# A change to a kernel

A Trainium2 kernel in Tile. Each change is traced through the code before it is run; then its result is given, and at the end why.

## The inputs

From the reference program:

~~~python
D_MODEL = 1024
BATCH = 1
SEQ = 256
DEPTH = 1
MEM_LEN = 256
EPS = 1e-6
LRU_WIDTH = 512
LRU_BLOCKS = 8
LRU_BLOCK = LRU_WIDTH // LRU_BLOCKS
CONV_WIDTH = 4
LRU_C = 8.0
MLA_HEADS = 8
QK_NOPE = 64
QK_ROPE = 32
QK_HEAD = QK_NOPE + QK_ROPE
V_DIM = 64
Q_LORA = 256
KV_LORA = 128
MLA_WIDTH = MLA_HEADS * V_DIM
ROPE_THETA = 10000.0
Q_BLOCK = 128
MIX_WIDTH = LRU_WIDTH + MLA_WIDTH
OFF_Y = LRU_WIDTH
OFF_CQ = 2 * LRU_WIDTH
OFF_CKV = OFF_CQ + Q_LORA
OFF_KR = OFF_CKV + KV_LORA
IN_COLS = OFF_KR + QK_ROPE
MEM_HEADS = 4
MEM_HEAD_DIM = 128
MEM_WIDTH = MEM_HEADS * MEM_HEAD_DIM
D_FF = 2816
FFN_CONV = 3
DEPTH_2 = 2
HEAD_DIM = 64
N_ATTN_HEADS = D_MODEL // HEAD_DIM
N_DIFF_HEADS = N_ATTN_HEADS // 4
DIL_GROUPS = ((128, 1), (512, 4), (2048, 16))
HEADS_PER_DIL = (N_ATTN_HEADS - N_DIFF_HEADS) // len(DIL_GROUPS)
N_DIL_HEADS = HEADS_PER_DIL * len(DIL_GROUPS)
DIL_WIDTH = N_DIL_HEADS * HEAD_DIM
DIFF_QK_DIM = HEAD_DIM // 2
DIFF_V_WIDTH = N_DIFF_HEADS * HEAD_DIM
def setup_inputs(seed=0):
    out = dict(first_inputs(seed))
    for name, value in second_inputs(seed + 1).items():
        if name != "x":
            out[name + "_2"] = value
    return out
def setup_inputs(seed=0):
    import zlib
    import numpy as np
    out = dict(_drawn_inputs(seed))
    spreads = {}
    factors = {'lru_b_a': 8.0,
     'lru_b_i': 8.0,
     'mem_attn_norm': 6.776,
     'mem_norm': 3.802,
     'mem_q_norm': 3.429,
     'mem_k_norm': 3.421,
     'ffn_conv_b': 3.707,
     'attn_norm_2': 2.848,
     'dil_q_gain_2': 8.0,
     'dil_k_gain_2': 8.0,
     'diff_q_gain_2': 8.0,
     'diff_k_gain_2': 5.434,
     'diff_lambda_q2_2': 6.539,
     'diff_lambda_k2_2': 2.824,
     'diff_out_gain_2': 24.886,
     'hgrn_norm_2': 33.785,
     'hgrn_out_gain_2': 109.476,
     'ffn_norm_2': 8.0,
     'moe_norm_2': 7.232}
    for name, (base, spread) in spreads.items():
        noise = np.random.default_rng([zlib.crc32(name.encode()), seed]).standard_normal(out[name].shape)
        drawn = base * np.exp(spread * noise) if base else spread * noise
        out[name] = __import__('jax').numpy.asarray(drawn.astype(out[name].dtype))
    for name, factor in factors.items():
        out[name] = (out[name] * factor).astype(out[name].dtype)
    return out
~~~

## The kernel

This version passes the check below. Parts that the changes do not touch are left out, as marked.

~~~python
from contextlib import ExitStack
import re
import numpy as np
import concourse.bass as bass
import concourse.tile as tile
from concourse import mybir
from concourse._compat import with_exitstack
F32 = mybir.dt.float32
F32R = mybir.dt.float32r
I32 = mybir.dt.int32
AF = mybir.ActivationFunctionType
ALU = mybir.AluOpType
AX = mybir.AxisListType
P = 128
T = 256
D = 1024
KD = D // P
# ... lines 18 to 38 left out
    at, out = 0, {}
    for name, w in widths:
        out[name] = (at, w)
        at += w
    return out, at
_PP = [
    ("attn_norm", 8), ("conv_w", 32), ("conv_b", 8), ("b_a", 8), ("b_i", 8), ("lam", 8),
    ("qa", 2), ("kva", 1), ("lru_on", 4), ("mem_attn_norm", 8), ("mem_norm", 8), ("memq", 1),
    ("ffn_norm", 8), ("fcw", 132), ("fcb", 44), ("attn_norm_2", 8), ("dilq", 1), ("dilk", 1),
    ("diffq", 1), ("diffk", 1), ("diffo", 1), ("ffn_norm_2", 8), ("hgrn_norm", 8), ("lb", 16),
    ("hgo", 1), ("mlaq", 32), ("mlak", 32), ("mlaqn", 1), ("mlakn", 1), ("mlao", 4), ("memk", 1), ("lams", 128),
    ("wr", 64), ("moe_g", 8),
]
_PPO, _PPN = _offsets(_PP)
_PP1 = _PPO["lru_on"][0]
_CC = [
    ("ident", 128), ("blk64", 128), ("blk32", 128), ("blkc64", 2), ("blkc32", 4), ("inv", 16),
    ("tri", 128), ("hmask", 128), ("reset", 256), ("iota1", 128), ("tri8", 64),
# ... lines 57 to 65 stand in the diff
s7 t6 ho1 t7 m2 ho9 o6 o7 | ho5 ho12 ho13 m3 ho14 ho2 sv ho6 sg ho10 ho3 a0 ho7 ho11 sv n0 a1 n1 x0 a2 ho15 n2 a3
pm x1 lg0 h0 x2 x3 h1 lg1 lg2 n3 lg3 h2 h3 tabm l0 rk l1 pl l2 ps sg oh l3 ga0 ga1 ga2 ga3"""
ORDER2 = """q0 q0 q0 k0 q3 n k0 q0 q3 lam sp q3 k0 k3 k3 k0 q3 k1 k3 k3 s3 s0 k1 k1 s1 q1 f0 k1 q1 s2 f1 q1 k2 s12 f2 k2 s13 q1
f3 k2 q2 f12 s14 q2 s15 f13 v0 s4 q2 s5 k2 f14 v0 s6 v1 q2 f4 v1 s7 s10 f6 s9 s8 v2 s11 f5 v2 f15 v3 v3 f11 vo0 f9
sh f8 f7 vo1 w13 f10 w15 w9 w12 w10 w14 w8 w11 w1 w0 w2 w6 w7 d0 w4 w5 d1 md0 w3 md1 g0 g1 g3 mq0 mr0 mr1 g2 mq1 O3
O1 O0 O2"""
OTHER = """af1 af2 af3 af4 af7 cv01 cv30 kT10 ka0 ka1 km1 kr0 kr1 me0 me1 me2 me3 mf0 qT00 qT04 qT10 qb1 va0 vm1"""
@with_exitstack
def tile_net(ctx, tc, A, out):
    nc = tc.nc
    V, S, G, PE = nc.vector, nc.scalar, nc.gpsimd, nc.tensor
    cpool = ctx.enter_context(tc.tile_pool(name="cst", bufs=1))
    rpool = ctx.enter_context(tc.tile_pool(name="res", bufs=1))
    wpool = ctx.enter_context(tc.tile_pool(name="wts", bufs=1))
    psum = ctx.enter_context(tc.tile_pool(name="psum", bufs=4, space=bass.MemoryType.PSUM))
    uid = [0]
    def nm(s):
        uid[0] += 1
        return f"{s}_{uid[0]}"
    def bank(tag="mm"):
        return psum.tile([P, 512], F32, tag=tag, name=nm(tag))
    xT = rpool.tile([P, KD, T], F32, tag="xT", name="xT")
    xin = A["xT"].rearrange("p (k t) -> p k t", k=KD)
# ... lines 89 to 91 left out
    def pv(name):
        o, w = _PPO[name]
        return pp[:, o:o + w]
# ... lines 95 to 97 left out
    ident = cv("ident")
# ... lines 99 to 129 left out
    def split(raw, hi, lo, eng=V):
        S.copy(hi, raw)
        eng.tensor_tensor(lo, raw, hi.bitcast(F32), op=ALU.subtract)
# ... lines 133 to 140 left out
        pool, tags, bufs = spot
        return [pool.tile([P, width], dtype, tag=t, bufs=bufs, name=nm(t)) for t in tags]
    def fetch(ap):
        raw, = place("raw", UC, F32)
# ... lines 145 to 148 left out
        raw = fetch(ap) if raw is None else raw
# ... lines 150 to 156 left out
    def mm3(o, w, wsl, x, xsl, start, stop):
        wh, wl = w
        xh, xl = x
        PE.matmul(o, lhsT=wh[wsl], rhs=xh[xsl], start=start, stop=False, skip_group_check=True)
        PE.matmul(o, lhsT=wl[wsl], rhs=xh[xsl], start=False, stop=False, skip_group_check=True)
        PE.matmul(o, lhsT=wh[wsl], rhs=xl[xsl], start=False, stop=stop, skip_group_check=True)
    def rsq(o, i, scale=1.0, post=None):
        act(o, i, AF.Ln, bias=eps, scale=scale)
        act(o, o, AF.Exp, scale=-0.5)
    def rsqrt(o, i, tmp, scale=1.0, t2=None):
# ... lines 167 to 171 left out
        V.tensor_scalar(x, i, scale, EPS, op0=ALU.mult, op1=ALU.add)
        V.tensor_scalar(o.bitcast(I32), x.bitcast(I32), 1, None, op0=ALU.logical_shift_right)
# ... lines 174 to 178 left out
    def spread(pool, r, tag="dg"):
        dg = pool.tile([P, 4, P] if tag == "pT" else [P, 2, P], F32, tag=tag, bufs=1 if tag == "dg" else 2, name=nm("dg"))
        o = bank()
        for t in range(2):
            V.tensor_scalar(dg[:, t, :], ident, r[:, t:t + 1], None, op0=ALU.mult)
# ... lines 184 to 192 left out
    def scaled(o, i, g, key, eng):
        if pick(key, eng) is S:
            S.activation(o, i, AF.Identity, scale=g)
        else:
            V.tensor_scalar(o, i, g, None, op0=ALU.mult)
    def flip(dst, srcs, rows, eng):
        b = bank()
        for j, s in enumerate(srcs):
            PE.transpose(b[:rows, j * P:(j + 1) * P], s, ident)
# ... lines 202 to 207 left out
    def squares(pool, src, tag="a8"):
        sq = pool.tile([P, KD, T], F32, tag=tag, name=nm("sq"))
        for k in range(0, KD, 2):
            S.activation(sq[:, k:k + 2, :], src[:, k:k + 2, :], AF.Square)
# ... lines 212 to 224 left out
    def gained(pool, src, gain, nb=KD, tag="a8"):
        hi = pool.tile([P, nb, T], F32R, tag=tag if tag == "a8" else "xgh", name=nm("xgh"))
        lo = pool.tile([P, nb, T], F32R, tag=tag if tag == "a8" else "xgl", name=nm("xgl"))
        for k in range(nb):
            S.activation(hi[:, k, :], src[:, k, :], AF.Identity, scale=gain[:, k:k + 1])
# ... lines 230 to 232 left out
    def proj(w, x, o):
        for k in range(KD):
            c = k * P
            mm3(o, w, (slice(None), slice(c, c + P)), x, (slice(None), k, slice(None)),
                k == 0, k == KD - 1)
# ... lines 238 to 241 left out
    def proj2_part(w, x, o, j, part, late=4):
        for k in (range(KD - late), range(KD - late, KD))[part]:
            mm3(o[:, j * T:(j + 1) * T], w[j], (slice(None), slice(k * P, (k + 1) * P)), x,
                (slice(None), k, slice(None)), k == 0 and j == 0, k == KD - 1)
# ... lines 246 to 250 left out
    def proj_k(w, x, k, acc, first, last):
        for f in range(8):
            c = f * P
            mm3(acc[f // 2][:, (f % 2) * T:(f % 2 + 1) * T], w, (slice(None), slice(c, c + P)),
                x, (slice(None), k, slice(None)), first and f % 2 == 0, last)
    def finish(w, xs, acc):
        for i in range(4):
            for j in range(2):
                x, k = xs[j]
                for f in (2 * i, 2 * i + 1):
                    c = f * P
                    mm3(acc[i][:, (f % 2) * T:(f % 2 + 1) * T], w[j], (slice(None), slice(c, c + P)),
# ... lines 263 to 268 left out
    px = ctx.enter_context(tc.tile_pool(name="px", bufs=1))
    S1 = ExitStack()
    pa = S1.enter_context(tc.tile_pool(name="pa", bufs=7))
# ... lines 272 to 277 left out
    xg = gained(px, xT, pv("attn_norm"), tag="xg")
    st = pa.tile([P, 96], F32, name="st", bufs=1)
    def pair(u, x, raw=None):
# ... lines 281 to 288 left out
    _, xr0 = pair(A["w_in"][1], xg, raw0)
# ... lines 290 to 294 left out
    _, xr1 = pair(A["w_in"][2], xg)
# ... lines 296 to 308 left out
    V.tensor_scalar(trn, trn, MAGIC, None, op0=ALU.add)
# ... lines 310 to 319 left out
    S.activation(z, pv("lam"), AF.Abs)
    act(z, z, AF.Exp, scale=-1.0)
    V.tensor_scalar(z2, z, 2.0, None, op0=ALU.add)
    V.reciprocal(z2, z2)
    V.tensor_tensor(z, z, z2, op=ALU.mult)
    V.tensor_tensor(z2, z, z, op=ALU.mult)
    V.tensor_scalar(sp, z2, 1.0 / 17, 1.0 / 15, op0=ALU.mult, op1=ALU.add)
    for d in (13, 11, 9, 7, 5, 3, 1):
        V.tensor_tensor(sp, sp, z2, op=ALU.mult)
        V.tensor_scalar(sp, sp, 1.0 / d, None, op0=ALU.add)
    V.scalar_tensor_tensor(sp, sp, 2.0, z, op0=ALU.mult, op1=ALU.mult)
    V.tensor_scalar(z, pv("lam"), -1.0, 0.0, op0=ALU.mult, op1=ALU.max)
    V.tensor_tensor(sp, sp, z, op=ALU.add)
    pos4, neg4 = lamp[:, 1, :], lamp[:, 2, :]
    V.tensor_scalar(pos4, sp, 4.0, None, op0=ALU.mult)
    V.tensor_scalar(neg4, sp, -4.0, None, op0=ALU.mult)
    hba, hbi = st[:, 64:72], st[:, 72:80]
    V.tensor_scalar(hba, pv("b_a"), 0.5, None, op0=ALU.mult)
    V.tensor_scalar(hbi, pv("b_i"), 0.5, None, op0=ALU.mult)
# ... lines 339 to 341 left out
    proj(w[0], xg, cqb[:, 0:T])
# ... lines 343 to 346 left out
    proj(w[1], xg, cqb[:, T:2 * T])
    sqc = pa.tile([P, 3, T], F32, tag="b3", bufs=5, name="sqc")
    S.activation(sqc[:, 0:2, :], cqp3, AF.Square)
    cq = pa.tile([P, 3, T], F32, tag="b3", bufs=5, name="cq")
    for b in range(2):
        S.activation(cq[:, b, :], cqp3[:, b, :], AF.Identity, scale=pv("qa")[:, b:b + 1])
# ... lines 353 to 359 left out
    def conv(b):
        for d in range(2):
            cw = lambda k: pv("conv_w")[:, (d * 4 + k) * 4 + b:(d * 4 + k) * 4 + b + 1]
            o, o0 = xc[:, b, d, :], 3 * d
            if pick(f"cv{b}{d}", S) is S:
                S.activation(o, xr[:, b, o0:o0 + T], AF.Identity, bias=pv("conv_b")[:, d * 4 + b:d * 4 + b + 1], scale=cw(0))
            else:
                V.tensor_scalar(o, xr[:, b, o0:o0 + T], cw(0), pv("conv_b")[:, d * 4 + b:d * 4 + b + 1],
# ... lines 368 to 370 left out
    def gate(b):
# ... lines 372 to 376 left out
        for d in range(2):
            c = d * 4 + b
            act(ga[:, b, d, :], gb[0][:, d * T:(d + 1) * T], AF.Tanh, bias=hba[:, c:c + 1], scale=0.5)
            act(gi[:, b, d, :], gb[1][:, d * T:(d + 1) * T], AF.Tanh, bias=hbi[:, c:c + 1], scale=0.5)
        for d in range(2):
            c = d * 4 + b
            act(la[:, b, d, :], ga[:, b, d, :], AF.Tanh, bias=pos4[:, c:c + 1], scale=pos4[:, c:c + 1])
# ... lines 384 to 387 left out
    def latent(t):
        tok = slice(t * P, (t + 1) * P)
        qn = pa.tile([P, 8, 96], F32, tag="b3", bufs=5, name=nm("qn"))
        kn = pa.tile([P, 8, 96], F32, tag="b3", bufs=5, name=nm("kn"))
        scr = pa.tile([P, 768], F32, tag="b3", bufs=5, name=nm("scr"))
# ... lines 393 to 395 left out
        for o, c0, n in ((qa, 0, 512), (qb, 512, 256)):
            for k in range(2):
                PE.matmul(o[:, :n], lhsT=cq[:, k, tok], rhs=uw["q"][:, k * 768 + c0:k * 768 + c0 + n],
# ... lines 399 to 403 left out
        for o, c0 in ((ka, 0), (va, 512)):
            PE.matmul(o, lhsT=cq[:, 2, tok], rhs=uw["kv"][:, c0:c0 + 512], start=True, stop=True)
        scaled(kn[:, :, 0:64], ka.rearrange("p (h d) -> p h d", h=8), scl[:, 2 + t:3 + t], f"ka{t}", S)
        scaled(vn[:, t, :], va, scl[:, 2 + t:3 + t], f"va{t}", S)
        S.activation(scr, qf, AF.Square)
        V.tensor_reduce(hs[:, t, 3, :], scr.rearrange("p (h d) -> p h d", h=8), axis=AX.X, op=ALU.add)
        k64 = scr[:, 0:512].rearrange("p (h d) -> p h d", h=8)
        S.activation(k64, kn[:, :, 0:64], AF.Square)
# ... lines 412 to 419 left out
        V.tensor_tensor(qn[:, :, 64:96], qn[:, :, 64:96], pv("mlaq")[:, None, :].to_broadcast([P, 8, 32]), op=ALU.mult)
# ... lines 421 to 428 left out
        V.tensor_tensor(kr[:, t, :], kr[:, t, :], pv("mlak"), op=ALU.mult)
        r1 = scr[:, 512:576].rearrange("p (a d) -> p a d", a=4)
        V.tensor_tensor(r1[:, 0], kr[:, t, 0:16], cs[:, t, 0, :], op=ALU.mult)
        V.tensor_tensor(r1[:, 1], kr[:, t, 16:32], cs[:, t, 1, :], op=ALU.mult)
        V.tensor_tensor(r1[:, 2], kr[:, t, 0:16], cs[:, t, 1, :], op=ALU.mult)
        V.tensor_tensor(r1[:, 3], kr[:, t, 16:32], cs[:, t, 0, :], op=ALU.mult)
        V.tensor_tensor(kr[:, t, 0:16], r1[:, 0], r1[:, 1], op=ALU.subtract)
        V.tensor_tensor(kr[:, t, 16:32], r1[:, 2], r1[:, 3], op=ALU.add)
# ... lines 437 to 441 left out
    V.tensor_tensor(gqk, pv("mlaqn"), pv("mlakn"), op=ALU.mult)
    qT = pa.tile([96, 8, T], F32, tag="a8", name="qT")
    kT = pa.tile([96, 8, T], F32, tag="a8", name="kT")
    def qk_flips(t):
        tok = slice(t * P, (t + 1) * P)
        for h in range(0, 8, 4):
            b = bank()
            for j in range(4):
                PE.transpose(b[:96, j * P:(j + 1) * P], kns[t][:, h + j, :], ident)
            scaled(kT[:, h:h + 4, tok], b[:96].rearrange("p (n t) -> p n t", n=4), gqk[:96], f"kT{t}{h}", S)
            flip(qT[:, h:h + 4, tok], [qns[t][:, h + j, :] for j in range(4)], 96, pick(f"qT{t}{h}", V))
    rx2 = st[:, 2:4]
    scl, scs_ = st[:, 4:8], st[:, 8:12]
    kr = pa.tile([P, 2, 32], F32, name="kr", bufs=1)
    uw = {}
    def gelu(i):
        y = pair(A["w_in"][3 + i], xg)[1]
# ... lines 459 to 477 stand in the diff
        small2 = bank("acc")
        for t in range(2):
            for k in range(2):
                PE.matmul(small2[:, t:t + 1], lhsT=sqc[:, k, t * P:(t + 1) * P], rhs=ones[:, 0:1],
                          start=k == 0, stop=k == 1)
        for t in range(2):
            PE.matmul(small2[:, 2 + t:3 + t], lhsT=sqc[:, 2, t * P:(t + 1) * P], rhs=ones[:, 0:1],
                      start=True, stop=True)
        V.tensor_tensor(rx2, rx, rx, op=ALU.mult)
        V.scalar_tensor_tensor(scs_[:, 0:2], small2[:, 0:2], 1.0 / 256, rx2, op0=ALU.mult, op1=ALU.mult)
        V.scalar_tensor_tensor(scs_[:, 2:4], small2[:, 2:4], 1.0 / 128, rx2, op0=ALU.mult, op1=ALU.mult)
        rsqrt(scl, scs_, st[:, 84:92])
        V.tensor_tensor(scl[:, 0:2], scl[:, 0:2], rx, op=ALU.mult)
        V.tensor_tensor(scl[:, 2:4], scl[:, 2:4], rx, op=ALU.mult)
    def low_weights():
# ... lines 493 to 496 left out
    def mem_part(what, u):
        if u == 0:
            mkv[what] = [bank("acc") for _ in range(2)]
        w = unit(A["w_mem_kv"][2 * what + u])
        for i in range(4):
            k = 4 * u + i
            for t in range(2):
                mm3(mkv[what][t], mp["mg"], (slice(None), k, slice(t * P, (t + 1) * P)), w[i // 2],
                    (slice(None), slice(i % 2 * 512, (i % 2 + 1) * 512)), k == 0, k == KD - 1)
    def mem_mean():
        small3 = bank()
        mean_tok(small3, mp["sqm"])
        rsqrt(rm, small3[:, 0:2], st[:, 40:44])
    vm = pa.tile([P, 2, 512], F32, tag="b4", bufs=4, name="vm")
    kTm = pa.tile([P, 4, T], F32, tag="b4", bufs=4, name="kTm")
    hm = pa.tile([P, 2, 2, 4], F32, name="hm", bufs=1)
# ... lines 513 to 519 stand in the diff
            S.activation(ks[:, 0:512], km, AF.Square)
            V.tensor_reduce(hm[:, 1, t, :], ks[:, 0:512].rearrange("p (h d) -> p h d", h=4), axis=AX.X, op=ALU.add)
            rsqrt(hm[:, 0, t, :], hm[:, 1, t, :], st[:, 44 + 8 * t:52 + 8 * t], 1.0 / 128)
            V.tensor_tensor(km.rearrange("p (h d) -> p h d", h=4), km.rearrange("p (h d) -> p h d", h=4),
                            hm[:, 0, t, :][:, :, None].to_broadcast([P, 4, P]), op=ALU.mult)
    def mem_flips():
        for t in range(2):
            b = bank()
            for h in range(4):
                PE.transpose(b[:, h * P:(h + 1) * P], kms[t][:, h * P:(h + 1) * P], ident)
            scaled(kTm[:, :, t * P:(t + 1) * P], b.rearrange("p (n t) -> p n t", n=4), pv("memk"), f"km{t}", S)
    memT = px.tile([P, KD, T], F32, tag="xgh", name="memT")
    nc.sync.dma_start(memT, A["memT"].rearrange("p (k t) -> p k t", k=KD))
    hsum = pa.tile([P, 4, T], F32, tag="b4", bufs=4, name="hsum")
    def recur(b):
        lb_ = pa.tile([P, 2, T], F32, tag="lb", bufs=1, name=nm("lb"))
        act(lb_, la[:, b], AF.Ln, bias=two1, scale=2.0)
        act(la[:, b], la[:, b], AF.Ln, bias=tiny, scale=4.0)
        for d in range(2):
            c = d * 4 + b
            act(ga[:, b, d, :], ga[:, b, d, :], AF.Exp, bias=neg4[:, c:c + 1], scale=neg4[:, c:c + 1])
        V.tensor_tensor(la[:, b], la[:, b], lb_, op=ALU.subtract)
        act(la[:, b], la[:, b], AF.Exp, bias=lhalf, scale=0.5)
# ... lines 543 to 548 left out
    mixh = pa.tile([P, KD, T], F32R, tag="a8", name="mixh")
    mixl = pa.tile([P, KD, T], F32R, tag="a8", name="mixl")
    pes, pTs, obs, oms = {}, {}, {}, {}
    def a_scores(i):
        t, h = i // 4, i % 4 * 2
        tok = slice(t * P, (t + 1) * P)
        s3 = bank().rearrange("p (h k) -> p h k", h=2)
        for j in range(2):
            PE.matmul(s3[:, j, :], lhsT=qT[:, h + j, tok], rhs=kT[:, h + j, :], start=True, stop=True)
        V.tensor_reduce(sm[:, t, 0, h:h + 2], s3, axis=AX.X, op=ALU.max)
# ... lines 559 to 561 left out
        for j in range(2):
            act(pe[:, j, :], s3[:, j, :], AF.Exp, bias=sm[:, t, 1, h + j:h + j + 1],
                scale=hs[:, t, 0, h + j:h + j + 1], accum_out=sm[:, t, 2, h + j:h + j + 1])
# ... lines 565 to 578 left out
    def a_norm(t):
        om = pa.tile([P, 512], F32, tag="om", bufs=2, name=nm("om"))
        scr = pa.tile([P, 768], F32, tag="b3", bufs=5, name=nm("scr"))
        oms[t] = om
        V.reciprocal(sm[:, t, 2, :], sm[:, t, 2, :])
        V.tensor_tensor(om.rearrange("p (h d) -> p h d", h=8), obs[t].rearrange("p (h d) -> p h d", h=8),
                        sm[:, t, 2, :][:, :, None].to_broadcast([P, 8, 64]), op=ALU.mult)
        S.activation(scr[:, 0:512], om, AF.Square, accum_out=st[:, 14 + t:15 + t])
        rsqrt(st[:, 12 + t:13 + t], st[:, 14 + t:15 + t], st[:, 80 + 2 * t:82 + 2 * t], 1.0 / 512)
        scaled(om, om, st[:, 12 + t:13 + t], f"om{t}", V)
    def a_out(t):
        tok = slice(t * P, (t + 1) * P)
        b = bank()
        for j in range(4):
            PE.transpose(b[:, j * P:(j + 1) * P], oms[t][:, j * P:(j + 1) * P], ident)
        for j in range(4):
            g1 = pv("mlao")[:, j:j + 1]
            src = b[:, j * P:(j + 1) * P]
            S.activation(mixh[:, 4 + j, tok], src, AF.Identity, scale=g1)
            V.scalar_tensor_tensor(mixl[:, 4 + j, tok], src, g1, mixh[:, 4 + j, tok].bitcast(F32),
                                   op0=ALU.mult, op1=ALU.subtract)
    def l_out():
        sq = pa.tile([P, 4, T], F32, tag="a8", name="sql")
        S.activation(sq, hsum, AF.Square)
# ... lines 603 to 605 left out
        for k in range(4):
            g1 = pv("lru_on")[:, k:k + 1]
            V.tensor_tensor(hsum[:, k, :], hsum[:, k, :], rl, op=ALU.mult)
            S.activation(mixh[:, k, :], hsum[:, k, :], AF.Identity, scale=g1)
            V.scalar_tensor_tensor(mixl[:, k, :], hsum[:, k, :], g1, mixh[:, k, :].bitcast(F32), op0=ALU.mult,
                                   op1=ALU.subtract)
    def mem_in():
        mp["mg"] = gained(pa, memT, pv("mem_norm"))
# ... lines 614 to 632 left out
    def m_in():
        dq["xg"] = gained(px, xT, pv("mem_attn_norm"), tag="xg")
        dq["sqq"] = pa.tile([P, 4, T], F32, tag="a8", name="sqq")
    def m_proj(hp):
        b = bank()
        qb[hp] = b.rearrange("p (b t) -> p b t", b=2)
        proj2(unit(A["w_mem_q"][hp]), dq["xg"], b)
# ... lines 640 to 645 left out
        V.tensor_tensor(ry2, ry, ry, op=ALU.mult)
    def m_query(hp):
        h2 = slice(2 * hp, 2 * hp + 2)
        scaled(qTm[:, h2, :], qb[hp], pv("memq"), f"qm{hp}", S)
        S.activation(dq["sqq"][:, h2, :], qb[hp], AF.Square)
# ... lines 651 to 663 left out
    def m_scores(h):
        s3 = bank().rearrange("p (t k) -> p t k", t=2)
        for t in range(2):
            PE.matmul(s3[:, t, :], lhsT=qTm[:, h, t * P:(t + 1) * P], rhs=kTm[:, h, :], start=True, stop=True)
        V.tensor_reduce(ss[:, 1, h, :], s3, axis=AX.X, op=ALU.max)
        return s3
    def m_exp(h, s3):
# ... lines 671 to 673 left out
        for t in range(2):
            act(pe[:, t, :], s3[:, t, :], AF.Exp, bias=ss[:, 2, h, t:t + 1],
                scale=ss[:, 0, h, t:t + 1], accum_out=ss[:, 3, h, t:t + 1])
# ... lines 677 to 686 left out
    def m_weigh(hp):
# ... lines 688 to 692 left out
                          rhs=mpT[h][:, k].rearrange("p t q -> p (t q)"), start=k == 0, stop=k == 1)
        oh = pa.tile([P, 2, T], F32R, tag="om", bufs=2, name=nm("oh"))
        ol = pa.tile([P, 2, T], F32R, tag="pe", bufs=3, name=nm("ol"))
        split(b.rearrange("p (b t) -> p b t", b=2), oh, ol)
        return oh, ol
    def m_out(hp, o, acc):
        w = unit(A["w_mem_o"][hp])
        if not acc:
            acc.extend(bank("acc") for _ in range(4))
        if hp:
            finish(w, [(o, 0), (o, 1)], acc)
            return
        for j in range(2):
            proj_k(w[j], o, j, acc, j == 0, False)
    macc = []
# ... lines 708 to 714 stand in the diff
                 K=lambda u: mem_part(0, u), V=lambda u: mem_part(1, u), memk=mem_keys, memf=mem_flips, aout=a_out,
                 lout=l_out, W=w_out, min=m_in, msq=m_sq, mmean=m_mean, Q=m_proj, mq=m_query, msc=lambda h: sc.__setitem__(h, m_scores(h)),
                 msl=m_scale, me=lambda h: m_exp(h, sc[h]), mv=m_values, mf=m_flip,
                 mw=lambda hp: mo.__setitem__(hp, m_weigh(hp)), mo=lambda hp: m_out(hp, mo[hp], macc))
    for step in ORDER.split():
        m = re.match(r"([a-zA-Z]+)(\d*)$", step)
        steps[m[1]](*([int(m[2])] if m[2] else []))
    add_out(macc)
    S1.close()
    def ffn(pool, wgu, wdn, gain, cell):
        xg = gained(px, xT, gain, tag="xg")
        sq = squares(pool, xT)
        acc = [bank("acc") for _ in range(4)]
        hs, prods = {}, {}
        stf = pool.tile([P, 8], F32, name="stf", bufs=1)
# ... lines 730 to 738 left out
        for i in range(NB_FF + LAG + 1):
            if i < NB_FF:
                w = unit(wgu[i])
                prods[i] = b = bank()
                if i == 0:
                    proj2(w, xg, b)
                else:
                    proj(w[0], xg, b[:, 0:T])
# ... lines 747 to 751 left out
                if i:
                    proj(w[1], xg, b[:, T:2 * T])
# ... lines 754 to 762 left out
    with tc.tile_pool(name="pf", bufs=1) as pf, tc.manual_schedule(engines={PE.engine}):
        def conv_cell(gu, b3, r, i):
            gs = pf.tile([P, 2, T], F32, tag="gs", bufs=2, name=nm("gs"))
            V.tensor_tensor(gs, b3, r[:, None, :].to_broadcast([P, 2, T]), op=ALU.mult)
            for j in range(2):
                f = j * NB_FF + i
                cw = lambda k: pv("fcw")[:, k * 44 + f:k * 44 + f + 1]
                src = gs[:, j, :]
                S.activation(gu[:, j, :], src, AF.Identity, bias=pv("fcb")[:, f:f + 1], scale=cw(1))
                V.scalar_tensor_tensor(gu[:, j, 1:T], src[:, 0:T - 1], cw(0), gu[:, j, 1:T], op0=ALU.mult, op1=ALU.add)
                V.scalar_tensor_tensor(gu[:, j, 0:T - 1], src[:, 1:T], cw(2), gu[:, j, 0:T - 1], op0=ALU.mult, op1=ALU.add)
        ffn(pf, A["w_ffn"], A["w_ffd"], pv("ffn_norm"), conv_cell)
    S2 = ExitStack()
    pb = S2.enter_context(tc.tile_pool(name="pb", bufs=4))
# ... lines 777 to 779 left out
    xg = gained(px, xT, pv("attn_norm_2"), tag="xg")
# ... lines 781 to 784 left out
    for i in range(2):
        V.scalar_tensor_tensor(la4[:, i, :], pv("lams")[:, i * 64:i * 64 + 32], 1.0,
                               pv("lams")[:, i * 64 + 32:i * 64 + 64], op0=ALU.mult, op1=ALU.mult,
# ... lines 788 to 795 left out
    def k_unit(i, rows=None):
# ... lines 797 to 799 left out
        gain, blk = (pv("dilk"), cv("blk64")) if i < 3 else (pv("diffk"), cv("blk32"))
        sk = pb.tile([P, 2, T], F32, tag="sk", bufs=2, name=nm("sk"))
        yield lambda: proj(w[0], xg, b[:, 0:T])
        yield lambda: proj(w[1], xg, b[:, T:2 * T])
        def evac():
            V.tensor_tensor(dst, b.rearrange("p (b t) -> p b t", b=2), rx2b(), op=ALU.mult)
            S.activation(sk, dst, AF.Square)
# ... lines 807 to 813 left out
    def q_unit(i):
        w = unit(A["w_qk"][i if i < 3 else 6])
        b = bank()
        b3 = b.rearrange("p (b t) -> p b t", b=2)
        gain, n, blk, d = (pv("dilq"), 2, cv("blkc64"), 64) if i < 3 else (pv("diffq"), 4, cv("blkc32"), 32)
        sk = pb.tile([P, 2, T], F32, tag="sk", bufs=2, name=nm("sk"))
        for part in range(2):
            if i == 0:
                yield lambda: [proj2_part(w, xg, b, j, part) for j in range(2)]
            else:
                yield lambda: proj(w[part], xg, b[:, part * T:(part + 1) * T])
        def evac():
            S.activation(sk, b3, AF.Square)
            S.activation(qT2[:, 2 * i:2 * i + 2, :], b3, AF.Identity, scale=gain)
# ... lines 828 to 843 left out
    def v_unit(u):
# ... lines 845 to 847 left out
        def tile_k(j):
            k = 2 * u + j
            for t in range(2):
                for c in range(2):
                    mm3(vb[2 * t + c], xg, (slice(None), k, slice(t * P, (t + 1) * P)), w[j],
                        (slice(None), slice(c * 512, (c + 1) * 512)), k == 0, k == KD - 1)
# ... lines 854 to 868 left out
    def head_scores(h):
        if h < 12:
            r0 = (h % 2) * 64
            probs[h] = scores(qT2[:, h // 2, :], kT2[:, h // 2, :], slice(r0, r0 + 64), h, h)
# ... lines 873 to 875 left out
        for i in range(2):
            r0 = (h % 2) * 64 + i * 32
            ss_.append(scores(qT2[:, 6 + h // 2, :], kT2[:, 6 + h // 2, :], slice(r0, r0 + 32),
# ... lines 879 to 882 left out
        for t, (a, e) in enumerate(SPAN):
            S.activation(ss_[0][:, a:e], ss_[0][:, a:e], AF.Identity, scale=ls[:, 2, t, c:c + 1])
# ... lines 885 to 896 left out
        V.tensor_tensor(rx2, r, r, op=ALU.mult)
# ... lines 898 to 901 left out
        V.tensor_scalar(nlam, nlam, LAM_INIT, None, op0=ALU.subtract)
    v2 = pb.tile([P, 2, D], F32, tag="a8", name="v2")
    def v_out(t):
        S.activation(v2[:, t, 0:512], vb[2 * t], AF.Identity, scale=rx[:, t:t + 1])
# ... lines 906 to 924 left out
        V.tensor_tensor(wgt, wgt, lse, op=ALU.mult)
# ... lines 926 to 937 left out
    def diff_norm(t):
# ... lines 939 to 943 left out
        S.activation(sd, o2[:, 768:D], AF.Square)
# ... lines 945 to 954 left out
    def mix(c, f0, n, gain=None):
        if not mixed:
            mixed.extend(pb.tile([P, KD, T], F32R, tag="a8", name=nm("mix")) for _ in range(2))
        tok = slice(c * P, (c + 1) * P)
        b = bank()
        for j in range(n):
            PE.transpose(b[:, j * P:(j + 1) * P], o2s[c][:, (f0 + j) * P:(f0 + j + 1) * P], ident)
        b3 = b.rearrange("p (n t) -> p n t", n=4)[:, 0:n]
        h, l = (m[:, f0:f0 + n, tok] for m in mixed)
        if gain is None:
            split(b3, h, l)
        else:
            S.activation(h, b3, AF.Identity, scale=gain)
            V.scalar_tensor_tensor(l, b3, gain, h.bitcast(F32), op0=ALU.mult, op1=ALU.subtract)
# ... lines 969 to 984 left out
    steps = dict(n=l_norm, lam=l_lam, sp=lambda: spr.__setitem__("x", spread(pb, rx)),
# ... lines 986 to 988 left out
                 md=lambda t: mix(t, 6, 2, pv("diffo")), O=a_out)
    for step in ORDER2.split():
        m = re.match(r"([a-zA-Z]+)(\d*)$", step)
        steps[m[1]](*([int(m[2])] if m[2] else []))
    add_out(a_acc)
    S2.close()
    with tc.tile_pool(name="pf2", bufs=1) as pf, tc.manual_schedule(engines={PE.engine}):
        def plain_cell(gu, b3, r, i):
            V.tensor_tensor(gu, b3, r[:, None, :].to_broadcast([P, 2, T]), op=ALU.mult)
        ffn(pf, A["w_ffn2"], A["w_ffd2"], pv("ffn_norm_2"), plain_cell)
# ... lines 999 to 1004 left out
    pc = SP.enter_context(tc.tile_pool(name="pc", bufs=1))
    S3.enter_context(tc.manual_schedule(engines={PE.engine}))
    xg = gained(px, xT, pv("hgrn_norm"), tag="xg")
# ... lines 1008 to 1017 left out
    def tmp(tag, bufs=2):
# ... lines 1019 to 1024 left out
    def q_unit(u, b3):
        q2 = qs[u]
        V.tensor_tensor(q2, b3, rx2b(), op=ALU.mult)
# ... lines 1028 to 1031 left out
    V.tensor_tensor(pv("wr").rearrange("p (k e) -> p k e", k=KD), pv("wr").rearrange("p (k e) -> p k e", k=KD),
                    pv("moe_g")[:, :, None].to_broadcast([P, KD, NE]), op=ALU.mult)
    lb0, lb1 = pv("lb")[:, 0:8], pv("lb")[:, 8:16]
# ... lines 1035 to 1038 left out
        V.tensor_tensor(mx, lb0, lb1, op=ALU.max)
        V.tensor_tensor(l0, lb0, mx, op=ALU.subtract)
        V.tensor_tensor(l1, lb1, mx, op=ALU.subtract)
        act(lsum, l0, AF.Exp)
        act(e1_, l1, AF.Exp)
        V.tensor_tensor(lsum, lsum, e1_, op=ALU.add)
        act(lsum, lsum, AF.Ln)
        V.tensor_tensor(l0, l0, lsum, op=ALU.subtract)
        V.tensor_tensor(l1, l1, lsum, op=ALU.subtract)
        V.tensor_tensor(cdif, l0, l1, op=ALU.subtract)
    dec = pc.tile([P, KD, 4], F32, name="dec", bufs=1)
    def f_unit(u, b3):
        fl, ta, tb = tmp("fl"), tmp("ta"), tmp("tb")
        lsn[u], bc[u] = two("lsn"), two("bc")
        V.tensor_tensor(fl, b3, rx2b(), op=ALU.mult)
        S.activation(ta, fl, AF.Abs)
        act(ta, ta, AF.Exp, scale=-1.0)
        act(ta, ta, AF.Ln, bias=one1)
        V.scalar_tensor_tensor(ta, fl, 0.0, ta, op0=ALU.min, op1=ALU.subtract)
# ... lines 1058 to 1062 left out
        act(tb, tb, AF.Exp, scale=-1.0)
        act(tb, tb, AF.Ln, bias=one1)
        V.tensor_tensor(ta, ta, tb, op=ALU.add)
# ... lines 1066 to 1068 left out
    def g_unit(u, b3):
        s2 = sg[u]
        ta = tmp("ta")
        V.scalar_tensor_tensor(s2, b3, -1.0, rx2b(), op0=ALU.mult, op1=ALU.mult)
        S.activation(ta, s2, AF.Abs)
        act(ta, ta, AF.Exp, scale=-1.0)
        act(ta, ta, AF.Ln, bias=one1)
        V.scalar_tensor_tensor(s2, s2, 0.0, ta, op0=ALU.max, op1=ALU.add)
# ... lines 1077 to 1098 left out
        V.tensor_tensor(qa, qa, q_, op=ALU.mult)
# ... lines 1100 to 1106 left out
    def h_scores(h):
        dm, qi, qa, ka, hb = hd[h]
        scb = bank()
        for c in range(4):
            r0, s0 = (c % 2) * 64, c * 64
            PE.matmul(scb[r0:r0 + 32, s0:s0 + 64], lhsT=ka[:, s0:s0 + 32], rhs=qa[:, s0:s0 + 64],
                      start=True, stop=True)
            PE.matmul(scb[r0 + 32:r0 + 64, s0 + 32:s0 + 64], lhsT=ka[:, s0 + 32:s0 + 64], rhs=hb[:, c, :],
                      start=True, stop=True)
        for p in range(2):
            PE.transpose(scb[:, 256 + p * P:256 + (p + 1) * P], dm[:, p * P:(p + 1) * P], ident)
# ... lines 1118 to 1152 left out
    def h_square(hp, obk):
        so = sqo[hp] = tmp("fl")
        S.activation(so, obk.rearrange("p (b t) -> p b t", b=2), AF.Square)
    def h_norm(hp, obk, n=2):
# ... lines 1157 to 1159 left out
        PE.matmul(mb_, lhsT=ones, rhs=sqo[hp].rearrange("p b t -> p (b t)"), start=True, stop=True)
# ... lines 1161 to 1163 left out
        for j in ways:
            act(ro[:, j], m3[:, j], AF.Ln, bias=eps, scale=1.0 / 128)
            V.scalar_tensor_tensor(ro[:, j], ro[:, j], 0.5, sg[hp][:, j], op0=ALU.mult, op1=ALU.add)
        for j in ways:
            o = og[:, 2 * hp + j.start:2 * hp + j.stop, :]
            act(ro[:, j], ro[:, j], AF.Exp, scale=-1.0)
            V.scalar_tensor_tensor(o, o3[:, j], pv("hgo"), ro[:, j], op0=ALU.mult, op1=ALU.mult)
# ... lines 1171 to 1173 left out
    def v_unit(u):
# ... lines 1175 to 1177 left out
        for j in range(2):
            k = 2 * u + j
            for t in range(2):
                for c in range(2):
                    mm3(vb[2 * t + c], xg, (slice(None), k, slice(t * P, (t + 1) * P)), w[j],
                        (slice(None), slice(c * 512, (c + 1) * 512)), k == 0, k == KD - 1)
            yield
    def v_out(t):
        S.activation(vi[:, t, 0:512], vb[2 * t], AF.Identity, scale=rx[:, t:t + 1])
        V.tensor_scalar(vi[:, t, 512:D], vb[2 * t + 1], rx[:, t:t + 1], None, op0=ALU.mult)
    def x_flip(n):
        t, half = n // 2, n % 2
        b = bank()
        for j in range(4):
            PE.transpose(b[:, j * P:(j + 1) * P], xT[:, half * 4 + j, t * P:(t + 1) * P], ident)
        S.copy(xtok[:, t, half * 512:(half + 1) * 512], b)
    hacc = {}
    def ho(t, c, u, w):
        if u == 0:
            hacc[t, c] = bank("acc")
        for j in range(2):
            mm3(hacc[t, c], (oh[u], ol[u]), (slice(None), j, slice(t * P, (t + 1) * P)), w[j],
# ... lines 1200 to 1214 left out
    def project(n):
        b3s[n] = pair(A["w_hqf"][n] if n < 8 else A["w_hg"][n - 8], xg)
# ... lines 1217 to 1221 left out
    steps = dict(p=project, n=lambda: norms(st3, sq), sp=lambda: spr.__setitem__("x", spread(pc, rx, "kt")),
# ... lines 1223 to 1225 left out
    for step in ORDER3.split("|")[0].split():
        m = re.match(r"([a-zA-Z]+)(\d*)$", step)
        steps[m[1]](*([int(m[2])] if m[2] else []))
# ... lines 1229 to 1249 left out
    steps = []
    for i in range(NE * NG + 1):
        if i < NE * NG:
            steps.append(("G", *seq[i], i))
        if i:
            steps.append(("D", *seq[i - 1], i - 1))
    uses = [(q, j, n) for what, q, j, i in steps for n in ((0, 1) if what == "G" else (2,))]
# ... lines 1257 to 1268 left out
    raws, parts, spent, held = [], [], set(), {}
# ... lines 1270 to 1297 left out
    xt = px.tile([P, KD, T], F32, tag="xgl", bufs=1, name="xt")
# ... lines 1299 to 1308 left out
    def quarter_norm(n):
        t, c = quarters[n]
        S.activation(bank(), xtok[:, t, c * 512:(c + 1) * 512], AF.Square, accum_out=qsum[:, n:n + 1])
# ... lines 1312 to 1332 left out
    moe_g = pv("moe_g")
    def token_high(n):
        t, c = quarters[n]
        cols = slice(c * 512, (c + 1) * 512)
        S.activation(uh[:, t, cols], xtok[:, t, cols], AF.Identity, scale=ru[:, t:t + 1])
# ... lines 1338 to 1342 left out
    wr = pv("wr").rearrange("p (k e) -> p k e", k=KD)
    banks = {}
    def logits(n):
# ... lines 1346 to 1348 left out
        for k in range(4 * c, 4 * c + 4):
            PE.matmul(banks["l"][:, t * 8:t * 8 + 8], lhsT=xt[:, k, t * P:(t + 1) * P], rhs=wr[:, k, :],
                      start=k == 0, stop=k == KD - 1)
    L = rank = s1 = s2 = sel = gate = pos1 = tmp2 = pl = posr = gater = None
    def ranks():
        nonlocal L, rank, s1, s2, sel, gate, pos1, tmp2, pl, posr, gater
        L, rank, s1, s2, sel, gate, pos1, tmp2, pl, posr, gater = (rt[:, i] for i in range(11))
# ... lines 1356 to 1358 left out
        V.tensor_tensor(cmp, other, own, op=ALU.is_gt)
        V.tensor_tensor(ceq, other, own, op=ALU.is_ge)
        V.copy_predicated(cmp, cv("tri8").bitcast(I32).rearrange("p (a b) -> p a b", a=8)[:, None].to_broadcast([P, 2, 8, 8]),
                          ceq)
        V.tensor_reduce(rank, cmp, axis=AX.X, op=ALU.add)
        V.tensor_scalar(sel, rank, 2.0, None, op0=ALU.is_lt)
# ... lines 1365 to 1379 left out
        V.tensor_tensor(c1, other, own, op=ALU.is_gt)
        V.tensor_tensor(c2, other, own, op=ALU.is_ge)
# ... lines 1382 to 1388 left out
        V.tensor_reduce(o, c1, axis=AX.X, op=ALU.add)
# ... lines 1390 to 1400 left out
    def order_gates():
        for t in range(2):
            V.tensor_copy(gater[:, t, 0:1], gate[:, t, 0:1])
            by_rank(gater[:, t, 1:8], gate[:, t, 1:8])
# ... lines 1405 to 1410 left out
        V.tensor_reduce(cnt, left, axis=AX.X, op=ALU.max)
# ... lines 1412 to 1421 left out
    v1, v2_, w1, w2 = (st4[:, 8 + 2 * i:10 + 2 * i] for i in range(4))
    def gates():
        V.tensor_scalar(s1, rank, 0.0, None, op0=ALU.is_equal)
        V.tensor_scalar(s2, rank, 1.0, None, op0=ALU.is_equal)
        V.tensor_tensor(tmp2, s1, L, op=ALU.mult)
        V.tensor_reduce(v1, tmp2, axis=AX.X, op=ALU.add)
        V.tensor_tensor(tmp2, s2, L, op=ALU.mult)
        V.tensor_reduce(v2_, tmp2, axis=AX.X, op=ALU.add)
        V.tensor_tensor(v2_, v2_, v1, op=ALU.subtract)
        V.tensor_tensor(v2_, v2_, ru, op=ALU.mult)
# ... lines 1432 to 1434 left out
        V.tensor_scalar(w1, v2_, 1.0, None, op0=ALU.add)
        V.reciprocal(w1, w1)
        V.tensor_tensor(w2, w1, v2_, op=ALU.mult)
        V.tensor_tensor(gate, s1, w1[:, :, None].to_broadcast([P, 2, 8]), op=ALU.mult)
        V.tensor_tensor(tmp2, s2, w2[:, :, None].to_broadcast([P, 2, 8]), op=ALU.mult)
        V.tensor_tensor(gate, gate, tmp2, op=ALU.add)
    def one_back(key, ranks_):
        b = bank()
        n = len(ranks_)
        for j in range(n):
            for t in range(2):
                c = (2 * j + t) * P
                PE.transpose(b[:, c:c + P], oneh[key][:, t, j, :].bitcast(F32), ident)
# ... lines 1448 to 1459 left out
    def gather(p, fp, js=(0, 1)):
        js = [j for j in js if j < len(TOGETHER[p])]
        qs_ = [TOGETHER[p][j] for j in js]
        if fp == 0:
            for q in qs_:
                if not wide(q):
                    if not narrow_x:
                        narrow_x.append(px.tile([P, 2, KD, P], F32, tag="xgl", bufs=1, name="xs"))
                elif q % 2:
                    gx[q] = [ptk.tile([P, 1024], F32R, tag=t, bufs=1, name=nm("xg" + t)).rearrange("p (k s) -> p k s", k=KD)
                             for t in ("hi", "lo")]
                else:
                    x = px.tile([P, 2, KD, P], F32R, tag="xgh", bufs=1, name=nm("xgh"))
# ... lines 1473 to 1486 left out
        for f in o:
            g = moe_g[:, f:f + 1]
            for i, q in enumerate(qs_):
                w = o[f][:, i * P:(i + 1) * P]
                if wide(q):
                    xh, xl = gx[q]
                    S.activation(xh[:, f, :], w, AF.Identity, scale=g)
                    V.scalar_tensor_tensor(xl[:, f, :], w, g, xh[:, f, :].bitcast(F32), op0=ALU.mult, op1=ALU.subtract)
                else:
                    S.activation(narrow_x[0][:, q % 2, f, :], w, AF.Identity, scale=g)
    tail = dict(o=heads_out, ho=ho_part, m=lambda hp: h_norm(hp, obs[hp], 1), sv=split_next, sg=lambda: split_next(G),
# ... lines 1498 to 1512 left out
    def flip_h(i):
        b = bank()
        h = hb.pop(i)
        if wide(seq[i][0]):
            for n in range(2):
                PE.transpose(b[:, n * P:(n + 1) * P], h[:, n * P:(n + 1) * P], ident)
# ... lines 1519 to 1521 left out
        else:
            PE.transpose(b[:, 0:P], h, ident)
# ... lines 1524 to 1526 left out
    def scatter(q):
# ... lines 1528 to 1530 left out
        for c in range(2):
            S.activation(yh[:, c, :], yb[q][c], AF.Identity, scale=g)
# ... lines 1533 to 1537 left out
        PE.matmul(b, lhsT=back[q][:, t * P:(t + 1) * P], rhs=yh[:, c, :], start=True, stop=False)
        PE.matmul(b, lhsT=back[q][:, t * P:(t + 1) * P], rhs=yl[:, c, :], start=False, stop=True)
# ... lines 1540 to 1565 left out
    def step_wide(what, q, j, i):
        if what == "G":
            b = bank()
            for n in range(4):
                w = piece()
                for c in range(2):
                    mm3(b, gx[q], (slice(None), 2 * n + c, slice(None)), w,
# ... lines 1573 to 1584 left out
        else:
            hT = hTs.pop(i)
            for n in range(2):
                w = piece()
                for c in range(2):
                    mm3(yb[q][c], hT, (slice(None), n, slice(None)), w, (slice(None), slice(c * 512, (c + 1) * 512)),
# ... lines 1591 to 1619 left out
    for what, q, j, i in steps:
# ... lines 1621 to 1641 left out
    def expert_rest(r, e):
        xg = px.tile([P, KD, P], F32, tag="xgh", bufs=1, name=nm("rx"))
        for fp in range(2):
# ... lines 1645 to 1653 left out
            for j in range(4):
                f = 4 * fp + j
                V.tensor_scalar(xg[:, f, :], b[:, j * P:(j + 1) * P], moe_g[:, f:f + 1], None, op0=ALU.mult)
        yb = [bank("acc") for _ in range(2)]
        for j in range(NG):
            b = bank()
            for half in range(2):
                w = fetch(A["w_moe"][e, j, half])
                for k in range(4):
                    PE.matmul(b, lhsT=xg[:, half * 4 + k, :], rhs=w[:, k * 512:(k + 1) * 512],
# ... lines 1664 to 1668 left out
            for i in range(2):
                PE.transpose(b[:, i * P:(i + 1) * P], h[:, i * P:(i + 1) * P], ident)
# ... lines 1671 to 1678 left out
        for c in range(2):
            S.activation(y[:, c, :], yb[c], AF.Identity, scale=gsl[:, r:r + 1])
# ... lines 1681 to 1718 left out
def _ffn(gate, up, down):
    return np.concatenate([_lay_a(gate, 1), _lay_a(up, 1)], axis=2), _lay_k(down, 2)
def _consts():
# ... lines 1722 to 1724 left out
    parts["ident"] = np.eye(P)
# ... lines 1726 to 1756 left out
def lay(x):
# ... lines 1758 to 1760 left out
    o["xT"] = np.ascontiguousarray(x["x"][0].T.reshape(KD, P, T).transpose(1, 0, 2)).reshape(P, KD * T)
    o["memT"] = np.ascontiguousarray(x["mem"][0].T.reshape(KD, P, T).transpose(1, 0, 2)).reshape(P, KD * T)
    o["pos"] = np.ascontiguousarray(x["positions"].reshape(2, P).T)
    p = {
        "attn_norm": _colsT(x["attn_norm"]), "conv_w": _colsT(x["lru_conv_w"]),
        "conv_b": _colsT(x["lru_conv_b"]), "b_a": _colsT(x["lru_b_a"]), "b_i": _colsT(x["lru_b_i"]),
        "lam": _colsT(x["lru_lambda"]), "qa": _colsT(x["q_a_norm"]), "kva": _colsT(x["kv_a_norm"]),
# ... lines 1768 to 1777 left out
        "memk": _colsT(x["mem_k_norm"]), "moe_g": _colsT(x["moe_norm_2"]),
        "lams": np.concatenate([_bc(x["diff_lambda_q1_2"]), _bc(x["diff_lambda_k1_2"]),
                                _bc(x["diff_lambda_q2_2"]), _bc(x["diff_lambda_k2_2"])], axis=1),
        "wr": x["moe_w_router_2"][0].reshape(KD, P, NE).transpose(1, 0, 2).reshape(P, KD * NE),
# ... lines 1782 to 1836 left out
~~~

## The check

Each version is built for the chip and then run in the instruction-level simulator with its race detector on. The run must end, and the outputs must be finite and agree with the reference within bounds. A version can fail by a data race, a semaphore race, a deadlock, NaN or inf, wrong values, a read of memory that it has not written, or a refusal by the build. The simulator fills memory that was never written with NaN and refuses most reads of bytes that still belong to an earlier tile. Tile gives a tile its slot at its first write; tiles of one tag take their slots in the order in which the code first writes them, while other ready work may be reordered; a deadlock over slots is found when the kernel is built. The race detector takes semaphore waits and drains, with what follows from them, as order. Queue order serves between TensorE's matmuls and transposes, except in the row-tile case below; on another engine it does not order a compute instruction's write after an earlier compute instruction's read, whatever the distance. It also counts as data races, when nothing orders them, two engines on one PSUM bank and 32-partition quadrant, reads included; two matmuls from different row tiles of one tiling mode into one bank and quadrant; and two Pool instructions in which different Q7 cores both read or both write the same 16 partitions, the cores being counted from each operand's start partition. A wait on an engine's compute instruction covers its earlier compute instructions. Most reads of SBUF or PSUM bytes last written under another tensor's name are refused, padding included.

## Change 1, to the kernel above

~~~diff
--- before.py
+++ after.py
@@ -57,9 +57,9 @@
     ("iota64", 128),
 ]
 _CCO, _CCN = _offsets(_CC)
-ORDER = """tabg gelu0 conv1 loww conv0 gate1 lowk gate0 lows gelu1 latent0 conv3 conv2 gate2 gate3 latent1 memin tabe flips0
-K0 flips1 s0 K1 f0 r2 s1 r3 s2 s3 r1 memmean r0 w0 f1 f2 s4 s5 w1 f3 s6 w2 s7 f4 f5 w3 w4 f6 lout w5 f7 w6 n0 w7 n1
-aout0 aout1 W0 memk W1 W3 W2 min Q0 msq memf mmean mq0 Q1 msc0 msl0 msc1 me0 mq1 msl1 msc3 me1 V0 me3 msc2 mf0 me2
+ORDER = """tabg gelu0 conv1 loww conv0 gate1 lowk gate0 lowf lows gelu1 latent0 conv3 conv2 gate2 gate3 latent1 memin tabe flips0
+K0 flips1 s0 K1 f0 r2 s1 r3 s2 s3 r1 memmean r0 w0 f1 f2 s4 s5 w1 f3 s6 w2 s7 f4 f5 w3 memk w4 f6 lout w5 f7 w6 n0 w7 n1
+W0 aout0 aout1 W1 W3 W2 min Q0 msq memf mmean mq0 Q1 msc0 msl0 msc1 me0 mq1 msl1 msc3 me1 V0 me3 msc2 mf0 me2
 V1 mf1 mf2 mv mw0 mf3 mw1 mo0 mo1"""
 ORDER3 = """xf0 p1 n p0 sp q0 p2 p3 q1 q2 q3 p5 tab p4 f0 f1 d0 v0 d1 v0 v1 xf1 xf2 v1 v2 v2 v3 s0 v3 s1 vo0 vo1 d2 t0 p8 t1 p6
 g0 o0 xf3 f2 s2 d3 p7 t2 f3 o1 d4 s3 m0 p9 t3 o2 d5 s4 p10 o3 t4 g1 g2 d6 p11 s5 o4 d7 m1 ho4 s6 t5 g3 ho0 ho8 o5
@@ -459,19 +459,24 @@
         g = gy[:, 2 * i:2 * i + 2, :]
         V.tensor_tensor(g, y, rx2b, op=ALU.mult)
         act(g, g, AF.Gelu_apprx_tanh)
+    low = {}
     def low_k():
         w = unit(A["w_in_c"])
         ckp = bank()
         proj(w[0], xg, ckp[:, :T])
+        krf = bank()
+        for k in range(KD):
+            mm3(krf[:32, :T], w[1], (slice(None), slice(k * 32, (k + 1) * 32)), xg, (slice(None), k, slice(None)),
+                k == 0, k == KD - 1)
+        krs = pa.tile([P, 2, T], F32, tag="pe", bufs=3, name="krs")[:32, 0, :]
+        V.tensor_copy(krs, krf[:32, :T])
+        S.activation(sqc[:, 2, :], ckp[:, :T], AF.Square)
+        S.activation(cq[:, 2, :], ckp[:, :T], AF.Identity, scale=pv("kva"))
+        low["krs"] = krs
+    def low_flip():
         krp = bank()
         for t in range(2):
-            for k in range(KD):
-                o = krp[:, t * 32:(t + 1) * 32]
-                wsl = (slice(None), slice(k * 32, (k + 1) * 32))
-                xsl = (slice(None), k, slice(t * P, (t + 1) * P))
-                mm3(o, xg, xsl, w[1], wsl, k == 0, k == KD - 1)
-        S.activation(sqc[:, 2, :], ckp[:, :T], AF.Square)
-        S.activation(cq[:, 2, :], ckp[:, :T], AF.Identity, scale=pv("kva"))
+            PE.transpose(krp[:, t * 32:(t + 1) * 32], low["krs"][:, t * P:(t + 1) * P], ident[:32, :32])
         for t in range(2):
             scaled(kr[:, t, :], krp[:, t * 32:(t + 1) * 32], rx[:, t:t + 1], f"kr{t}", V)
     def low_scale():
@@ -513,7 +518,7 @@
     kms = []
     def mem_keys():
         for t in range(2):
-            km = pa.tile([P, 512], F32, tag="om", bufs=2, name=nm("km"))
+            km = pa.tile([P, 768], F32, tag="b3", bufs=5, name=nm("km"))[:, 0:512]
             ks = pa.tile([P, 768], F32, tag="b3", bufs=5, name=nm("ks"))
             kms.append(km)
             scaled(km, mkv[0][t], rm[:, t:t + 1], f"km{t}", S)
@@ -708,7 +713,7 @@
     def m_values():
         for t in range(2):
             scaled(vm[:, t, :], mkv[1][t], rm[:, t:t + 1], f"vm{t}", S)
-    steps = dict(conv=conv, gate=gate, gelu=gelu, lowk=low_k, lows=low_scale, loww=low_weights, latent=latent,
+    steps = dict(conv=conv, gate=gate, gelu=gelu, lowk=low_k, lowf=low_flip, lows=low_scale, loww=low_weights, latent=latent,
                  flips=qk_flips, tabg=lambda: table("gelu_apprx_tanh_and_others"),
                  tabe=lambda: table("natural_log_exp_and_others"),
                  s=a_scores, f=a_flip, w=a_weigh, n=a_norm, r=recur, memin=mem_in, memmean=mem_mean,
~~~

### Trace

1. Diff hunks in order.
 - `ORDER`: `lowf` added after `gate0`; `memk` moved from after `W0` to between `w3` and `w4`; `W0` moved ahead of `aout0 aout1`.
 - `low_k`: k_rope is now computed transposed, 32 rows by 256 tokens, in a second bank `krf`. It is copied to `krs`, a tile of tag `pe` (bufs=3), and kept in the dict `low`.
 - `low_flip`: two PE transposes of `krs` into the bank `krp`, then the scaling into `kr`.
 - `mem_keys`: `km` moves from tag `om` (bufs=2) to tag `b3` (bufs=5), with a view `[:, 0:512]`.
 - `steps`: `lowf=low_flip`.

2. Matmul algebra of `krf`. The old call was `mm3(o, xg, xsl, w[1], wsl, ...)`: token rows, 32 columns. The new one makes `w[1][:, k*32:(k+1)*32]` stationary (K=128, M=32) and `xg[:, k, :]` moving (N=256). The output is [32, 256], which matches `krf[:32, :T]`.
 - k=0 starts the group, k=3 adds, and k=7 stops it. The three products are wh·xh, wl·xh, wh·xl; the old ones were xh·wh, xl·wh, xh·wl. They are the same set, so precision is kept.
 - N=256 floats fill 1 KiB of a 2 KiB bank. Only one group is open there, so `first_mm` clears nobody else's bits.

3. Copy to `krs`. `V.tensor_copy(krs, krf[:32, :T])` reads fp32 PSUM at partition 0 and writes fp32 SBUF at partition 0. The tile is [P, 2, T], and the view `[:32, 0, :]` is [32, 256]. Does this enlarge tag `pe`? `ol` in `m_weigh` is already [P, 2, T] with tag `pe`, bufs=3, 2 KiB per partition. No growth follows.

4. Transposes. `low["krs"][:, t*P:(t+1)*P]` is [32, 128], `ident[:32, :32]` matches its 32 partitions, and the output is [128, 32] at columns 0:32 and 32:64.
 - All three are F32, so the copy is not rounded to F32R.
 - The second transpose may clear bits in the bank, but nothing accumulates; the Trainium skill's PSUM page says clearing touches bits and not data.
 - Could the row-tile rule bite? Both inputs start at partition 0, hence the same row tile. The slot's earlier owner was evacuated by another engine before reuse, and that release is waited on.
 - Partitions 32..127 of `krs` are never written; the slices start from `[:32]`, so they are never read either.

5. Who writes before `lowf` reads? `low["krs"] = krs` is set in `lowk`, two steps earlier. `rx` was already read in the old `low_k` at an earlier position. `kr` is first read in `latent0`, after `lowf lows gelu1`. `sqc[:, 2, :]` and `cq[:, 2, :]` are still written in `lowk`, ahead of `lows` and `latent0`. The regex `([a-zA-Z]+)(\d*)$` splits `lowf` into name and empty argument, and `low_flip()` takes none.

6. Banks around `lowk`. Tag `mm` has 4 slots. The write order is `ckp`, `krf`, then gate0's banks (`gb[0]`, `gb[1]`), then `krp`. `ckp` is freed by two ScalarE activations, `krf` by the VectorE copy, and gate0's banks by the Tanh activations. Each reader depends only on earlier PE work, so `krp` waits on nothing that comes after it. The scaled reads of `krp` both follow both transposes; `OTHER` names `kr0` and `kr1` alike, so they are on one engine. No bank is shared by two unordered engines.

7. Tag `pe` slots. `krs` is first written before any `a_scores` tile, and its last read is in `lowf`. At `s0` it needs nothing from the softmax. Slots for the `pe` tiles there come free without a cycle.

8. `mem_keys` earlier: inputs. `mkv[0]` is complete after `K0 K1`, and `rm` after `memmean`, both before `w3`. `hm` is its own tile. Scratch is `st[:, 44:52]` and `st[:, 52:60]`. Neighbours in the printed lines are 40:44 (`memmean`), 64:80 (`hba`, `hbi`), 80:84 (`a_norm`) and 12:16. No overlap with these. Identity and Square need no particular set switch: the ScalarE page describes cheap functions as filler in every set, and `rsqrt` shows VectorE shift arithmetic.

9. Tag `b3` slots, run by hand. `sqc`, `cq`, qn0, kn0, scr0 fill five. After `lows`, `sqc` is free. latent1 takes slots for qn1 and kn1 from `sqc` and scr0; scr1 takes `cq`'s slot, since the last read of `cq`, the kv matmul, precedes `S.activation(scr, qf, AF.Square)` in code. So at that point five are live and no other long-lived `b3` tile can exist.
 - `flips0 flips1` free the four q/k tiles, which happens well before `memk`.
 - `memk`: km0, ks0, km1, ks1 take four. `n0` scr takes the fifth or ks0's slot; `n1` scr takes a released one. Only km0 and km1 stay until `memf`, leaving three slots.
 - Does anything that `memf` waits on need those two slots? The printed `l_out`, `a_out`, `m_in`, `m_proj` take no `b3` tile. The body of `w_out` is left out and cannot be checked. No cycle is visible.

10. Tag `om`. Had km stayed there, km0 and km1 ahead of `n0` would have held both slots until `memf`, while `aout0` sits before it. The move to `b3` removes that. Now om0 and om1 are freed by `aout`, then `oh` takes a slot per `mw`.
 - Views: `km.rearrange("p (h d) -> p h d", h=4)` on 512 of 768 columns is legal in form, like `scr[:, 0:512].rearrange`. `kms[t][:, h*P:(h+1)*P]` ends at 512, all written.

11. `W0` before `aout`. `w_out` is left out. The LRU half of the mix is k=0..3, written by `l_out` at `lout`, and the attention half is `mixh[:, 4 + j, tok]`, written by `a_out`. If unit u covers k=2u and 2u+1, as `m_out` does with `proj_k`, `W0` reads only 0 and 1. The body cannot confirm it.
 - `W1 W3 W2` still follow both `aout`s. Weight units are requested in the same sequence, as neither `memk` nor `aout` fetches any.
 - Four `acc` banks for `W0`: `obs[0]` and `obs[1]` are released by `n0` and `n1`, `mkv[0]` by `memk`. All are now earlier in the order, so the wait is satisfiable.

12. Weighing. No printed line gives a race, an unwritten read, an illegal operand or a slot cycle. The riskiest new access is `W0` reading the mix before `aout`; `l_out` writing `mixh[:, k, :]` for k 0..3 before it closes it, provided the unseen `w_out` walks units in order. Second is `km` holding two `b3` slots through to `memf`, closed by `bufs=5`. The forecast is a pass.

Verdict before the run: it passes the check (chance of passing: 86 in 100).

### Result

The version passed the check. It also gave the right result on a Trainium2 chip.

## Why change 1 passed

A near version deadlocked:

~~~text
DeadlockException: Deadlock detected!
Tile om_138_1237 (needed by I-1240, InstTensorTensor from kernel.py::589) is waiting for a slot of tag 'om' of pool 'pa' (bufs=2); all of that tag's slots are held by km_128_1152, km_130_1170.
Tile hi_159_1425 (needed by I-1427, InstTensorCopy from kernel.py::131) is waiting for a slot of tag 'hi' of pool 'wts' (bufs=4); all of that tag's slots are held by hi_147_1283, hi_149_1287, hi_154_1367, hi_156_1371.
Tile acc_144_1279 (needed by I-1303, InstMatmult from kernel.py::160) is waiting for a slot of tag 'acc' of pool 'psum' (bufs=4); all of that tag's slots are held by acc_109_1068, acc_132_1188, acc_142_1277, acc_143_1278.
[cut]
~~~

From that version to this one:

~~~diff
--- before.py
+++ after.py
@@ -519,5 +519,5 @@
     def mem_keys():
         for t in range(2):
-            km = pa.tile([P, 512], F32, tag="om", bufs=2, name=nm("km"))
+            km = pa.tile([P, 768], F32, tag="b3", bufs=5, name=nm("km"))[:, 0:512]
             ks = pa.tile([P, 768], F32, tag="b3", bufs=5, name=nm("ks"))
             kms.append(km)
~~~

The weakest place is `memk` moved ahead of `n0` and `n1` in `ORDER`. `mem_keys` fills two `km` tiles that stay live until the transposes of `memf`, and `memf` comes after `aout0 aout1`, `W1 W3 W2`, `min`, `Q0` and `msq`. With `km` in tag `om` (bufs=2), both slots are held when `a_norm` first writes its own `om`. The message shows this: `om_138_1237` waits while `km_128_1152` and `km_130_1170` hold the tag. The normalised tiles feed `aout`, whose transposes stand before those of `memf`, so neither side can move.

The `acc` line likely follows from it. `acc_144_1279`, probably the third bank of `W0`, waits on `acc_109_1068` and `acc_132_1188`, which fit `obs[0]` and `obs[1]`, read by the blocked `a_norm`. The message does not name those pairs.

The one changed line puts `km` in `b3` (bufs=5). The q/k tiles are free after the flips, so `km` holds two slots until `memf` and three remain for `ks` and `scr`. `om` is left to `a_norm`, then `oh`. The deciding rule, from Tile and the message: a tag's slot returns only after its holder's last use, which for `km` is the read in `memf`. In the kernel before the change, `memk` stood after `aout1`, so `km` came after both `om` tiles.

The trace in hindsight. The forecast was right. Step 10 decided it: `km0` and `km1` in `om` would hold both slots until `memf`, with `aout0` before it, as the near run's message shows. Step 9's count closes the move: five `b3` slots, two held, three left. Step 11 names the two `obs` banks and `mkv[0]` as what `W0` needs back.

Step 11 rested on the unprinted body of `w_out`, step 9 on it too, and step 8 on taking Square as filler, which the ScalarE page does not list for the sets. The result settles the first two doubts: `W0` ahead of `aout` gives right values, and no `b3` cycle exists.

To carry over. When a step is moved earlier in a fixed order, list the tiles it leaves live until its last reader and check, per tag, that every tile first written in between still finds a slot, above all where that later tile's own reader precedes the holder's reader.
